# A change to a kernel

A Trainium2 kernel in raw Bass. Each change is traced through the code before it is run; then its result is given, and at the end why.

## The inputs

From the reference program:

~~~python
D_MODEL = 1024
BATCH = 1
SEQ = 512
DEPTH = 1
N_META = 16
D_MIX = 2 * D_MODEL
D_SSD = D_MIX // 2
SSD_HEAD_DIM = 64
SSD_HEADS = D_SSD // SSD_HEAD_DIM
SSD_GROUPS = 2
SSD_HEADS_PER_GROUP = SSD_HEADS // SSD_GROUPS
SSD_STATE = 128
SSD_CONV = 4
SSD_CHUNK = 256
D_XBC = D_SSD + 2 * SSD_GROUPS * SSD_STATE
D_S5 = D_MIX - D_SSD
S5_GROUP_WIDTH = 16
S5_GROUPS = D_S5 // S5_GROUP_WIDTH
S5_STATE = 64
D_FF = 4 * D_MODEL
D_IN_PROJ = D_SSD + D_XBC + SSD_HEADS + D_S5
NORM_EPS = 1e-5
DT_MIN = 0.001
DT_MAX = 0.1
_first_inputs = first_inputs
_narrow_inputs = first_inputs
DEPTH_2 = 2
CTX_LEN = 256
GRID_W = 64
CONV_DIM = 512
CONV_K = 31
NA_HEADS = 8
HEAD_DIM = 64
NA_DIM = NA_HEADS * HEAD_DIM
NA_KH_MAX = 8
NA_KW = 16
ROPE_THETA = 10000.0
FFN_DIM = 2816
FFN_CONV_K = 3
N_BRANCH = 2
EPS = 1e-6
GLU_END = 2 * CONV_DIM
QKV_END = GLU_END + 3 * NA_DIM
IN_DIM = QKV_END + N_BRANCH * D_MODEL
_drawn_inputs = setup_inputs
def setup_inputs(seed=0):
    out = dict(first_inputs(seed))
    for name, value in second_inputs(seed + 1).items():
        if name != "x":
            out[name + "_2"] = value
    return out
def setup_inputs(seed=0):
    import zlib
    import numpy as np
    out = dict(_drawn_inputs(seed))
    spreads = {}
    factors = {'lam_re': 6.675,
     'ctx_2': 2.748,
     'norm1_g_2': 8.0,
     'conv_dw_b_2': 8.0,
     'conv_ln_g_2': 8.0,
     'conv_ln_b_2': 8.0,
     'na_rpb_2': 8.0,
     'norm2_g_2': 6.392,
     'ffn_dw_b_2': 6.896,
     'final_norm_g_2': 2.837}
    for name, (base, spread) in spreads.items():
        noise = np.random.default_rng([zlib.crc32(name.encode()), seed]).standard_normal(out[name].shape)
        drawn = base * np.exp(spread * noise) if base else spread * noise
        out[name] = jnp.asarray(drawn.astype(out[name].dtype))
    for name, factor in factors.items():
        out[name] = (out[name] * factor).astype(out[name].dtype)
    return out
~~~

## The kernel

This version passes the check below. Parts that the changes do not touch are left out, as marked.

~~~python
import itertools
import math
import numpy as np
import concourse.bass as bass
import concourse.mybir as mybir
from concourse.alu_op_type import AluOpType as ALU
F32 = mybir.dt.float32
F32R = mybir.dt.float32r
ACT = mybir.ActivationFunctionType
AX = mybir.AxisListType
P = 128
DM = 1024
NT = DM // P
SEQ, N_META = 512, 16
TM = SEQ + N_META
HALF = TM // 2
# ... lines 17 to 19 left out
NCH = 5
FRONT = NCH * CHUNK - TM
S5_G, S5_H, S5_P = 64, 16, 64
LB = 8
NB = TM // LB
# ... lines 25 to 41 left out
R = 4
# ... lines 43 to 59 left out
def vec_layout():
    at = 0
    for name, n in ([("g_mix", 8), ("cw0", 12), ("cw1", 12), ("cw2", 12), ("cw3", 12), ("cb", 12),
                     ("dtb", 1), ("alog", 1), ("dskip", 8), ("g_ssd", 8), ("b_glu", 16), ("g_s5", 8),
                     ("g_mlp", 8), ("g_final", 8), ("gf2", 8), ("c", 16), ("eps5", 1), ("eps6", 1), ("halfpi", 1), ("one", 1)]
# ... lines 65 to 70 left out
NVEC = vec_layout()
CONST = {"ident": 0, "ones": 128, "ones512": 256, "tri": 384, "rot": 512, "cos": 640, "sin": 1152, "keep": 1664}
NCONST = 1664 + NCH * CHUNK
class Steps:
    def __init__(self, sem, names, first=0):
        self.sem, self.names, self.n = sem, names, len(names)
# ... lines 77 to 83 left out
    def past(self, step, i=0, back=0):
        return (i + (self.first + CREDIT - back)) * self.n + self.names.index(step) + 1
def build(nc, A, out, ud, yd, pd):
# ... lines 87 to 104 left out
    XB = NT * TM * 4
    xhi = at("xhi", [P, NT, TM], O_X, F32R)
    xlo = at("xlo", [P, NT, TM], O_X + XB, F32R)
# ... lines 108 to 117 left out
    O_V = O_C + NCONST * 4
    vec = at("vec", [P, NVEC], O_V)
# ... lines 120 to 128 left out
    ps = nc.alloc_psum_tensor("ps", [P, 8, 512], F32)
# ... lines 130 to 136 left out
    keep = cst[0:16, CONST["keep"]:CONST["keep"] + NCH * CHUNK]
    def col(name, k=0):
        return vec[:, bass.ds(VEC[name][0] + k, 1)]
    def colr(name, n, k=0):
        return vec[:, VEC[name][0] + k:VEC[name][0] + k + n]
# ... lines 142 to 149 left out
    s_cst = sem("const_landed")
# ... lines 151 to 172 left out
    def acc(s, T):
        return ps[:, 2 * s, 0:T] if T <= 512 else ps[:, 2 * s:2 * s + 2, 0:HALF]
    def flat(ap, T):
        return ap if T <= 512 else ap.rearrange("p (a b) -> p a b", a=2)
    def split_hi(act, g, i=0, rb=0):
        if g >= N_UNITS or whole(g):
            return
        s, rnd = slot(g, i, rb)
        act.wait_ge(landed[s], (raw_round(g, i, rb) + 1) * 16)
        act.wait_ge(unit_done[s], rnd + 1)
        act.activation(whi[:, s], wraw[:, s], ACT.Copy).then_inc(hi_done[s], 1)
# ... lines 184 to 194 left out
    def act_units(act, U, n, per=4):
        def body(i):
            for j in range(per):
                split_hi(act, U + j + R, i, per // R)
        loop(act, min(n, (N_UNITS - R - U) // per), body)
    def parts_of(s, T, wide):
        if not wide:
            return [(s, 0, T)]
        return [(2 * s, 0, T)] if T <= 512 else [(2 * s, 0, HALF), (2 * s + 1, HALF, TM)]
# ... lines 204 to 209 left out
    def pe_unit(pe, g, i, rb, xh, xl, T, nk=8, dual=False, wide=False, c0=0, more=None, half=None):
# ... lines 211 to 227 left out
        for kt in range(nk):
# ... lines 229 to 233 left out
        for kt in range(nk):
# ... lines 235 to 238 left out
    def pe_quad(pe, g, i, rb, xh, xl, T, nk=8, hi=None, lo=None, wide=False, c0=0, more=None, between=None, held=None, early=None):
        tail = nk - 2
        def product(j, w, x, kt, start=False, stop=False):
# ... lines 242 to 247 left out
        if whole(g):
# ... lines 249 to 256 left out
            if between:
                between()
# ... lines 259 to 268 left out
        for kt in range(tail):
# ... lines 270 to 294 left out
        if between:
            between()
# ... lines 297 to 313 left out
    NS = SA + 32 * K
    nsq = at("nsq", [P, 2, TM], NS)
    nacc = at("nacc", [P, TM], NS + 8 * TM)
    nrs = at("nrs", [P, TM], NS + 12 * TM)
    ntt = at("ntt", [P, 2, TM], NS + 16 * TM)
    nst = at("nst", [P, 2, 5], NS + 24 * TM)
    n_sq, n_acc, n_sum, n_root, n_rec, n_row, n_t, n_hi, n_lo, n_fin = (
        steps("norm_square", "sq"), steps("norm_squares_added", "acc"), steps("norm_sum", "sum"),
        steps("norm_root", "root"), steps("norm_reciprocal", "rec"), steps("norm_row", "row"),
        steps("norm_scaled", "t"), steps("norm_hi", "hi"),
# ... lines 324 to 333 left out
    def norm_add(dve, n, kt, T):
        a = nacc[:, 0:T]
        dve.wait_ge(n_sq.sem, n_sq.past("sq", squares(n) + kt))
        if kt == 0:
            if n:
                dve.wait_ge(n_sum.sem, n_sum.past("sum", n - 1))
            dve.tensor_copy(a, nsq[:, 0, 0:T]).then_inc(n_acc.sem, 1)
# ... lines 341 to 356 stand in the diff
        act.wait_ge(n_sum.sem, n_sum.past("sum", n))
        tail = T % P
        if sums is None:
            ins = act.activation(nst[:, 0, 0:R], ps[:, R:2 * R, 0:1].rearrange("p a b -> p (a b)"), ACT.Sqrt, bias=col(eps))
        elif T > P:
            ins = act.activation(nst[:, 0, 0:T // P], ps[:, sums, 0:T // P], ACT.Sqrt, bias=col(eps))
        if tail:
            ins = act.activation(nst[0:tail, 0, T // P:T // P + 1], ps[0:tail, 6, T // P:T // P + 1], ACT.Sqrt, bias=col(eps)[0:tail])
        ins.then_inc(n_root.sem, 1)
    def scaled_tile(n, kt, T):
        return ps[:, 4 + kt % 2, 0:T] if n in (NORM["l0a"], NORM["l1a"], NORM["l1b"]) else ntt[:, kt % 2, 0:T]
    def norm_hi_act(act, n, kt, T, shift=None, dst=None, one=False):
        act.wait_ge(n_t.sem, n_t.past("t", t_before[n] + kt))
        b = shift(kt) if shift else 0.0
        act.activation((x1 if one else (dst or halves(T))[0])[:, kt, 0:T], scaled_tile(n, kt, T), ACT.Identity, bias=b).then_inc(n_hi.sem, 1)
    def raw_hi_act(act, n, kt, src, g, dst):
        act.activation(dst[:, kt, 0:SEQ], src(kt), ACT.Copy, scale=g(kt)).then_inc(n_hi.sem, 1)
    def raw_row_dve(dve, n):
        r = norm_row_dve(dve, n, SEQ)
        dve.tensor_copy(nrs[:, 0:SEQ], r)
        dve.drain()
        return nrs[:, 0:SEQ]
# ... lines 379 to 381 left out
    def keep_busy(pe, bank, n):
        for _ in range(n):
            pe.matmul(ps[:, bank, 0:2 * P], ident, cst[:, 0:2 * P], start=True, stop=True)
# ... lines 385 to 395 left out
    def norm_sums_pe(pe, n, T, bank=6):
# ... lines 397 to 400 left out
    def norm_rows_pe(pe, n, T):
        pe.wait_ge(n_rec.sem, n_rec.past("rec", n))
        for j, w in token_tiles(T):
            for lo, hi in [(j * P, j * P + w)] if T <= 512 or j != 2 else [(256, 264), (264, 384)]:
                bank, at0 = (7, 0) if T <= 512 else (6, 0) if lo < HALF else (7, HALF)
                last = pe.matmul(ps[:, bank, lo - at0:hi - at0], nst[0:w, 1, j:j + 1].to_broadcast([w, P]),
                                 ident[0:w, lo - j * P:hi - j * P], start=True, stop=True)
        last.then_inc(n_row.sem, 1)
    def norm_dve(dve, n, src, T, gain, split=True, shift=None, dst=None, one=False):
        norm_rec_dve(dve, n, T)
        if split:
            norm_scale_dve(dve, n, src, T, gain, shift, dst, one)
        else:
            norm_in_place_dve(dve, n, src, T, gain)
    def norm_rec_dve(dve, n, T):
        dve.wait_ge(n_root.sem, n_root.past("root", n + (1 if n else 0)))
        tail = T % P
        if T > P:
            ins = dve.reciprocal(nst[:, 1, 0:T // P], nst[:, 0, 0:T // P])
        if tail:
# ... lines 421 to 431 stand in the diff
            dve.scalar_tensor_tensor(src(kt), src(kt), gain(kt), r, ALU.mult, ALU.mult).then_inc(n_fin.sem, 1)
        dve.drain()
    def norm_scale_dve(dve, n, src, T, gain, shift=None, dst=None, one=False, also=None):
        r = norm_row_dve(dve, n, T)
        yhi, ylo = dst or halves(T)
# ... lines 437 to 443 stand in the diff
                dve.drain()
                scaled(kt + 1)
            dve.wait_ge(n_hi.sem, n_hi.past("hi", h0 + kt))
            if not one:
                b = shift(kt) if shift else 0.0
                dve.scalar_tensor_tensor(ylo[:, kt, 0:T], t(kt), b, yhi[:, kt, 0:T].bitcast(F32),
                                         ALU.add, ALU.subtract).then_inc(n_lo.sem, 1)
# ... lines 451 to 453 left out
    NORM = {"mix": 0, "ssd": 1, "s5": 2, "mlp": 3, "c0a": 4, "final1": 5, "l0a": 6, "c0b": 7, "l0b": 8,
# ... lines 455 to 470 left out
    xin = at("xin", [P, NT, TM], O_HH)
    cin = at("cin", [P, 2, 3 + TM + 1], O_HH)
    cac = at("cac", [P, 2, TM], O_HH + 8 * (TM + 4))
    zs = at("zs", [P, NT, SEQ], O_HL)
    xbc = at("xbc", [P, XBC_TILES, NCH * CHUNK], SC + 4 * NT * TM)
    ad = at("ad", [16, 2, NCH * CHUNK], TB)
    sp1 = at("sp1", [16, 2], TB + 6144)
    adt = at("adt", [P, NCH, 2, 16], TB + 6208)
    nad = at("nad", [P, NCH, 16], TB + 6848)
    dte = at("dte", [P, NCH, 16], TB + 7168)
    dca = at("dca", [P, NCH, 16], TB + 7488)
    dtx = at("dtx", [16, TM], O_H)
    dty = at("dty", [16, TM], O_H + 2112)
# ... lines 484 to 489 left out
    def proj_pe(pe):
        loop_u = lambda base, n, T, c0=0: loop(pe, n, lambda i: [
            pe_unit(pe, base + j, i, 1, xhi, xlo, T, wide=True, c0=c0) for j in range(4)])
        pe_quad(pe, U_U, 0, 0, xhi, xlo, TM, wide=True, **normed("mix"))
        loop_u(U_U + R, 1, TM)
        pe_unit(pe, U_DT, 0, 0, xhi, xlo, TM, wide=True)
        loop_u(U_XBC, 3, TM)
        loop_u(U_Z, 2, SEQ, N_META)
    def proj_act(act):
        for m in range(NT):
# ... lines 500 to 503 left out
            act.activation(uk[:, m % 2].rearrange("p k (a c) -> p a c k", a=2),
                           ps[:, 2 * s:2 * s + 2, 0:HALF].rearrange("p a (c k) -> p a c k", k=LB), ACT.Copy).then_inc(acc_free[s], 1)
            split_hi(act, U_U + m + R)
# ... lines 507 to 510 left out
        act.activation(flat(dtx[:, :], TM), ps[0:16, 2 * s:2 * s + 2, 0:HALF], ACT.Identity, bias=col("dtb")[0:16]).then_inc(acc_free[s], 1)
        act.activation(sp1[:, 0:1], col("alog")[0:16], ACT.Exp).then_inc(s_dta.sem, 1)
        split_hi(act, U_DT + R)
# ... lines 514 to 521 left out
        for m in range(XBC_TILES):
# ... lines 523 to 525 left out
            act.activation(flat(cin[:, m % 2, 3:3 + TM], TM), acc(s, TM), ACT.Copy)
            act.wait_ge(s_xbc.sem, s_xbc.past("x", m, 2))
            act.activation(flat(cac[:, m % 2], TM), acc(s, TM), ACT.Identity, scale=col("cw3", m), bias=col("cb", m)).then_inc(acc_free[s], 1)
            split_hi(act, U_XBC + m + R)
# ... lines 530 to 532 left out
        for m in range(NT):
# ... lines 534 to 536 left out
            if m < R:
                split_hi(act, U_Z + m + R)
    def proj_dve(dve):
# ... lines 540 to 556 left out
        for m in range(XBC_TILES):
# ... lines 558 to 560 left out
            for k in range(3):
                ins = dve.scalar_tensor_tensor(o, cin[:, j % 2, k:k + TM], col(f"cw{k}", m), o, ALU.mult, ALU.add)
# ... lines 563 to 571 left out
    f_c, f_r = steps("ada_turned", "cols"), steps("ada_scalar", "rows", "ada")
# ... lines 573 to 584 left out
    def ada_rows(act, a):
        act.wait_ge(ada_used, 16 * a + 16)
        act.wait_ge(f_c.sem, f_c.past("cols", a, 1))
        for part in range(4):
            h = slice(32 * part, 32 * part + 2)
            ins = act.activation(ar[h], ps[h, 3, :], ACT.Copy)
# ... lines 591 to 593 left out
    def ada_cols(act, a):
        act.wait_ge(f_c.sem, f_c.past("cols", a))
        cols = ps[:, turned_bank(a), 0:32].rearrange("p (j a c) -> p a j c", j=4, a=4)
        act.activation(mod[:, :].rearrange("p l m c -> p (l m c)")[:, 32 * a:32 * a + 32].rearrange("p (a j c) -> p a j c", a=4, j=4),
                       cols, ACT.Copy).then_inc(f_r.sem, 1)
    def ada_turn(pe, a):
        pe.wait_ge(f_r.sem, f_r.past("rows", a))
        pe.wait_ge(f_r.sem, f_r.past("ada", a, 1))
# ... lines 602 to 606 left out
    def ada_dve(dve):
        dve.wait_ge(f_r.sem, f_r.past("ada", N_ADA // 16 - 1))
# ... lines 609 to 633 left out
    d_min, d_yv, d_xe, d_cb, d_wm, d_sv = (steps("ssd_clamped", "min"), steps("ssd_y_read", "yv"), steps("ssd_x_to_end", "xe"),
                                           steps("ssd_cb_masked", "cb"), steps("ssd_weights", "wm"), steps("ssd_state", "sv"))
# ... lines 636 to 646 left out
    def ssd_prologue_pe(pe):
        all_freed(pe, U_OUT1)
        pe.wait_ge(s_dtd.sem, s_dtd.past("dt"))
        for c in range(NCH):
# ... lines 651 to 655 left out
    def ssd_turn_pe(pe, c):
# ... lines 657 to 663 left out
        for g in range(2):
            if c < NCH - 1:
# ... lines 666 to 677 left out
    def ssd_y_pe(pe, c, g):
        i = 2 * (c - 1) + g
        pe.wait_ge(d_wm.sem, d_wm.past("wm", i))
# ... lines 681 to 694 left out
    def ssd_sums_pe(pe, c):
        pe.wait_ge(d_sq.sem, d_sq.past("sq", c - 1))
        for kt in range(NT):
            last = pe.matmul(ps[:, 4, c - 1:c], xbc[:, kt, chunk(c)], ones[:, 0:1], start=kt == 0, stop=kt == NT - 1)
        if c == NCH - 1:
            last.then_inc(n_sum.sem, 1)
    def ssd_pe(pe):
        ssd_prologue_pe(pe)
        ssd_turn_pe(pe, 0)
        for c in range(1, NCH):
            a = 16 * (c - 1)
            ada = lambda b, e: ada_pe(pe, a + b, a + e) if c < NCH - 1 else None
            ssd_rows_pe(pe, c, 0)
            ssd_rows_pe(pe, c, 1)
            if c > 1:
                ada_turn(pe, c - 2)
                ssd_y_pe(pe, c - 1, 0)
                pe.wait_ge(f_r.sem, f_r.past("ada", c - 2))
# ... lines 713 to 715 left out
            ada(0, 2)
            ssd_rows_pe(pe, c, 2)
            ada(2, 4)
            if c > 1:
                ssd_y_pe(pe, c - 1, 1)
            ssd_rows_pe(pe, c, 3)
            ada(4, 8)
# ... lines 723 to 732 stand in the diff
        i = 4 * (c - 1) + q
        act.wait_ge(d_min.sem, d_min.past("min", i))
        act.wait_ge(d_ce.sem, d_ce.past("ce", 2 * (c - 1) + q // 2, 2))
        act.activation(eb[:, heads_of(q)], ps[:, 4 + q % 2].rearrange("p (h l) -> p h l", h=4), ACT.Exp).then_inc(d_eb.sem, 1)
    def ssd_decay_act(act, c, g):
        act.wait_ge(d_min.sem, d_min.past("min", 4 * (c - 1) + 2 * g + 1))
        for h in range(8 * g, 8 * g + 8):
            last = act.activation(wd[:, c % 2, h], wd[:, c % 2, h], ACT.Exp, bias=nad[:, c, h:h + 1])
        last.then_inc(d_w.sem, 1)
    def ssd_keep_act(act, c):
# ... lines 743 to 745 left out
        act.activation(btok[:, :], ps[:, 2, 0:256].rearrange("p (a b) -> p a b", a=2), ACT.Copy).then_inc(d_bt.sem, 1)
    def ssd_state_act(act, c):
        act.wait_ge(d_sv.sem, d_sv.past("sv", c - 1))
        act.wait_ge(d_y.sem, d_y.past("y", 2 * (c - 1) - 1))
        for h in range(16):
            last = act.activation(st[:, (c + 1) % 2, h], st[:, c % 2, h], ACT.Copy, scale=dca[:, c, h:h + 1])
        last.then_inc(d_sd.sem, 1)
    def ssd_square_act(act, c):
        if c < NCH - 1:
# ... lines 755 to 758 left out
    def ssd_act(act):
        act.wait_ge(d_scal.sem, d_scal.past("scal"))
        act.activation(dte[:, :], dte[:, :], ACT.Exp)
        act.activation(dca[:, :], ps[:, 3, 256:256 + 16 * NCH].rearrange("p (c h) -> p c h", c=NCH), ACT.Exp).then_inc(d_exps.sem, 1)
        ssd_keep_act(act, 0)
        for c in range(1, NCH):
# ... lines 765 to 770 left out
            if c < NCH - 1:
                ssd_keep_act(act, c)
                ssd_state_act(act, c)
            if c < NCH - 1:
# ... lines 775 to 777 left out
            if c == NCH - 1:
                act.wait_ge(ada_used, ADA_SSD)
                for g in range(U_OUT1, U_OUT1 + R):
                    split_hi(act, g)
        for kt in range(NT):
            act.wait_ge(d_gd.sem, d_gd.past("g", 1))
            raw_hi_act(act, NORM["ssd"], kt, ysrc, g1("g_ssd"), hhi)
        ssd_square_act(act, NCH - 1)
    def ssd_pool(pool):
        def gate(c):
            pool.wait_ge(d_yv.sem, d_yv.past("yv", 2 * (c - 1) + 1))
            y = Y[:, :, chunk(c - 1)]
            pool.tensor_tensor(y, y, zs[:, :, chunk(c - 1)], ALU.mult).then_inc(d_gp.sem, 1)
        all_freed(pool, U_OUT1)
        for c in range(1, NCH):
            for g in range(2):
                i = 2 * (c - 1) + g
                pool.wait_ge(d_eb.sem, d_eb.past("eb", 4 * (c - 1) + 2 * g + 1))
# ... lines 796 to 801 stand in the diff
                pool.wait_ge(ada_used, ADA_SSD)
                for g in range(U_OUT1, U_OUT1 + R):
                    split_lo(pool, g)
            if c == 2:
                pool.wait_ge(d_ph, 1)
                for k in range(PHASES_DVE, 4):
                    s5_phases(pool, k)
# ... lines 809 to 818 left out
    def ssd_x_dve(dve, c):
# ... lines 820 to 827 left out
        if c < NCH - 1:
# ... lines 829 to 841 left out
    def ssd_dve(dve):
# ... lines 843 to 847 left out
        dve.tensor_copy(adt[:, :], ps[:, 3, 64:64 + 32 * NCH].rearrange("p (c k h) -> p c k h", c=NCH, k=2))
        dve.drain()
        dve.tensor_tensor(dte[:, :], ps[:, 3, 256:256 + 16 * NCH].rearrange("p (c h) -> p c h", c=NCH), adt[:, :, 0], ALU.subtract)
        dve.tensor_scalar(nad[:, :], adt[:, :, 0], -1.0, None, ALU.mult).then_inc(d_scal.sem, 1)
        for c in range(1, NCH):
# ... lines 853 to 865 left out
            for g in range(2):
                dve.wait_ge(d_w.sem, d_w.past("w", 2 * (c - 1) + g))
                w = wd[:, c % 2, group(g)]
                dve.tensor_tensor(w, w, cbm[:, g].unsqueeze(1).to_broadcast([P, 8, CHUNK]), ALU.mult).then_inc(d_wm.sem, 1)
            if c < NCH - 1:
                ssd_state_dve(dve, c)
        c = NCH - 1
# ... lines 873 to 879 left out
        for kt in range(NT):
            raw_lo_dve(dve, NORM["ssd"], kt, ysrc, g1("g_ssd"), hhi, hlo)
    ysrc = lambda kt: Y[:, kt]
    def add_pe(pe, U, n, xh, xl, T, nk=8, hi=None, lo=None, more=None):
        pe_quad(pe, U, 0, 0, xh, xl, T, nk, hi=hi, lo=lo, more=more)
        loop(pe, n - 1, lambda i: [pe_unit(pe, U + R + j, i, 1, xh, xl, T, nk, more=more) for j in range(4)])
    def add_unit_dve(dve, g, i, rb, m, dst, T, gate=None, other=None, r=None):
# ... lines 887 to 891 left out
        d = dst[:, m, 0:T]
# ... lines 893 to 900 left out
    def add_dve(dve, U, n, dst, T, gate=None, other=None):
        loop(dve, n, lambda i: [add_unit_dve(dve, U + j, i, 1, i * 4 + j, dst, T, gate, other) for j in range(4)])
        dve.drain()
    def add_norm_dve(dve, U, n, dst, T, gate=None):
        for m in range(NT):
            add_unit_dve(dve, U + m, 0, 0, m, dst, T, gate)
# ... lines 907 to 910 left out
    def add_norm_act(act, U, n, src, T):
        added = lambda e, kt: e.wait_ge(acc_free[(U + kt) % R], read_out(U + kt))
        root_ahead(act)
        for m in range(NT):
            split_hi(act, U + m + R)
# ... lines 916 to 967 left out
    f_tab, f_v, f_l = steps("s5_tables", "tab"), steps("s5_scan", "rot", "sp"), steps("s5_lo", "lo")
# ... lines 969 to 1061 left out
    def s5_phases(eng, c):
# ... lines 1063 to 1071 left out
        elif c == 3:
            ins.then_inc(d_pp, 1)
    def s5_load(sp, i):
        if i >= 3:
            sp.wait_ge(f_y.sem, f_y.past("y", i - 3))
        for k in range(LB):
            sp.dma_start(u3[i % 3][16 * k:16 * k + 16], ud[i].rearrange("(g h) (k c) -> k h g c", g=8, k=LB)[k]).then_inc(s_u3[i % 3], 16)
# ... lines 1079 to 1153 left out
    def s5_bat_pe(pe, i):
        pe.wait_ge(f_tab.sem, f_tab.past("tab", i))
        pe.wait_ge(f_r.sem, f_r.past("ada", max([a for k, a in ADA_END.items() if k <= i - 3], default=2)))
# ... lines 1157 to 1190 left out
    def s5_y_pe(pe, i, between):
        n = NBW - 1
        pe.wait_ge(f_v.sem, f_v.past("sp", i))
# ... lines 1194 to 1203 left out
        between()
# ... lines 1205 to 1235 left out
    def s5_bat_act(act, i):
        b = head_bank(i)
        act.wait_ge(f_hd.sem, f_hd.past("bat", i))
        for r in range(2):
            act.activation(dec[:, i % 2, r, :, 1:], s5m8[:, 4 * i:4 * i + 4].unsqueeze(2).to_broadcast([P, 4, NBW - 1]), ACT.Copy)
        act.activation(bat[:, :], ps[:, b:b + 2].rearrange("p r (q m) -> p r q m", q=4), ACT.Copy).then_inc(f_a.sem, 1)
    def s5_kernel_act(act, i):
# ... lines 1243 to 1247 left out
        if i:
            act.activation(k[:, 0], ps[0:16, b + 2].rearrange("p (q m) -> p q m", q=4), ACT.Copy)
            ins = act.activation(k[:, 1].rearrange("p (a q) m -> p a q m", a=2),
                                 ps[0:16, 6:8, 256:512].rearrange("p a (q m) -> p a q m", q=2), ACT.Copy)
        else:
            ins = act.activation(k, ps[0:16, b + 2:b + 4].rearrange("p g (q m) -> p g q m", q=4), ACT.Copy)
# ... lines 1254 to 1259 left out
    def s5_hi(act, i):
        act.wait_ge(s_yr[i], 16)
        act.activation(hhi[:, i], yf[:, i % 2], ACT.Copy).then_inc(f_h.sem, 1)
# ... lines 1263 to 1268 left out
    def s5_act(act):
# ... lines 1270 to 1274 left out
        for i in range(NT):
            if i == NT - 1:
                split_hi(act, U_GLU + 2)
# ... lines 1278 to 1290 left out
            elif i == NT - 1:
                split_hi(act, U_GLU + R - 1)
            if i:
                s5_hi(act, i - 1)
            if i == NT - 2:
                for g in range(U_GLU, U_GLU + 2):
                    split_hi(act, g)
# ... lines 1298 to 1300 left out
    def glu_hi_pe(pe, kt):
        if kt == 1:
            pe.wait_ge(f_r.sem, f_r.past("ada", N_ADA // 16 - 1))
        pe.wait_ge(f_h.sem, f_h.past("hi", kt))
    def glu_act(act):
# ... lines 1306 to 1308 left out
        src = lambda kt: s5o[:, kt]
        for m in range(NT):
            g = U_GLU + 2 * m
            split_hi(act, g + R)
# ... lines 1313 to 1316 left out
            split_hi(act, g + 1 + R)
# ... lines 1318 to 1324 left out
        norm_root_act(act, n, SEQ, "eps5")
    def glu_dve(dve):
        n, src = NORM["s5"], lambda kt: s5o[:, kt]
# ... lines 1328 to 1342 left out
    def out2_act(act):
        n = NORM["mlp"]
        added = lambda e, kt: e.wait_ge(acc_free[(U_OUT2 + kt) % R], read_out(U_OUT2 + kt))
        for m in range(NT):
            split_hi(act, U_OUT2 + m + R)
# ... lines 1348 to 1351 left out
        for kt in range(NT):
# ... lines 1353 to 1355 left out
        norm_root_act(act, n, SEQ, "eps5")
# ... lines 1357 to 1364 left out
        for kt in range(NT):
# ... lines 1366 to 1368 left out
    def raw_pe(pe, U, n, xh, xl, sums, late=None):
        pe_quad(pe, U, 0, 0, xh, xl, SEQ, early=sums, between=lambda: norm_rows_pe(pe, NORM[n], SEQ), **normed(n))
# ... lines 1371 to 1377 left out
    def raw_sums_ssd(pe):
        for c in range(1, NCH):
# ... lines 1380 to 1384 left out
    def mlp_pe(pe):
        n = NORM["mlp"]
        def chunk(c, b, last=False):
            pe_quad(pe, U_FF + 16 * b, c, 4, xah, xal, SEQ, early=None if b else lambda: norm_sums_pe(pe, n, SEQ),
                    between=None if b else lambda: norm_rows_pe(pe, n, SEQ), **normed("mlp"))
# ... lines 1390 to 1402 left out
    def mlp_act(act, context):
        act.dma_start(resc[:, :], A["ctxT"]).then_inc(s_c, 16)
        first = NORM["c0a"]
        def chunk(c):
            for m in range(8):
# ... lines 1408 to 1410 left out
                split_hi(act, U_FF + m + R, c, 4)
                act.wait_ge(m_v.sem, m_v.past("v", c * 8 + m))
                act.activation(hhi[:, m], rv[:, m % 2], ACT.Copy).then_inc(m_h.sem, 1)
                for kt in (2 * m, 2 * m + 1) if c is LAST and m < 4 else ():
                    norm_square(act, first, kt, context.src, CTX, lambda e, kt: e.wait_ge(s_c, 16))
            if c is not LAST:
                for m in range(8):
                    split_hi(act, U_FF + 8 + m + R, c, 4)
        loop(act, LAST, chunk)
        chunk(LAST)
        norm_root_act(act, first, CTX, "eps6")
        for m in range(R):
            split_hi(act, N_B1 - 8 + m + R)
        for kt in range(NT):
            norm_hi_act(act, first, kt, CTX, context.modv(0), one=True)
# ... lines 1426 to 1428 left out
        norm_root_act(act, NORM["final1"], SEQ, "eps5")
    def mlp_dve(dve, context):
# ... lines 1431 to 1457 left out
        norm_scale_dve(dve, first, context.src, CTX, context.gain(0), context.modv(0), one=True)
# ... lines 1459 to 1501 left out
    class Pass:
        def __init__(self, key, layer, lat, U):
# ... lines 1504 to 1522 left out
            self.c_a, self.c_p = s("conv_a", "sq0", "sq1", "sq2", "sq3", "root", passes=1), s("conv_p", "mu", "var", "row", passes=1)
# ... lines 1524 to 1534 left out
        def src(self, kt):
            return self.res[:, kt, 0:self.T]
        def gain(self, k):
            return lambda kt: gm[:, self.l, k, kt, self.ci:self.ci + 1]
# ... lines 1539 to 1564 left out
    def kv_act(act, p, then):
        n = then.norm(0)
        for kt in range(NT):
            norm_square(act, n, kt, then.src, then.T, SUMS[then.key + "a"])
        for j in range(4):
            s, rnd = slot(p.U + j)
            act.wait_ge(unit_done[s], rnd + 2)
            act.activation(kctx[:, j], ps[:, s, 0:p.T], ACT.Copy).then_inc(acc_free[s], 1)
            if j == 0:
                norm_root_act(act, n, then.T, "eps6")
            split_hi(act, p.U + j + R)
        for j in range(4):
# ... lines 1577 to 1579 left out
            act.activation(gv[:, j], ps[:, s, 0:p.T], ACT.Copy).then_inc(acc_free[s], 1)
            split_hi(act, g + R)
            for kt in ((0, 1), (2, 3), (4,), (5, 6, 7))[j]:
                norm_hi_act(act, n, kt, then.T, then.modv(0))
    def kv_dve(dve, p, then):
        n = then.norm(0)
        for kt in range(NT):
            norm_add(dve, n, kt, then.T)
        norm_rec_dve(dve, n, then.T)
        norm_scale_dve(dve, n, then.src, then.T, then.gain(0), then.modv(0))
# ... lines 1590 to 1619 left out
        for kt in range(NT):
# ... lines 1621 to 1623 left out
        for kt in range(NT):
# ... lines 1625 to 1670 left out
    def values_pe(pe, p, n):
# ... lines 1672 to 1674 left out
        if j == 0:
# ... lines 1676 to 1678 left out
            elif hp:
# ... lines 1680 to 1691 left out
    def mix_pe(pe, p):
        xh = whole_of(p, xah)
        if p.one:
            pe_quad(pe, p.U, 0, 0, xh, xal, p.T, between=lambda: norm_sums_pe(pe, NORM["final1"], SEQ), **normed(p.key + "a"))
            norm_rows_pe(pe, NORM["final1"], SEQ)
        elif p.l == 0:
# ... lines 1698 to 1734 left out
    def evac_act(act, p, g):
# ... lines 1736 to 1739 left out
        if k == "gate":
            if h % 4 == 0:
                act.wait_ge(p.a_pv.sem, p.a_pv.past("values", h // 4 * p.nj + p.nj - 1))
            act.activation(gt[:, h, 0:p.T], a, ACT.Sigmoid if g >= p.U + 30 else ACT.Copy).then_inc(acc_free[s], 1)
        elif k == "v":
            if h:
                act.wait_ge(p.x_v.sem, p.x_v.past("done", 3 * h - 1 if p.lat else h - 1))
            act.activation(bycol(vraw[:, 0:p.T]) if p.lat else vraw[:, 0:p.T], grid(a) if p.lat else a, ACT.Copy).then_inc(acc_free[s], 1)
        elif p.lat:
# ... lines 1749 to 1751 left out
            act.activation(raw[:, i], a, ACT.Copy, scale=DH ** -0.5 if k == "q" else 1.0).then_inc(acc_free[s], 1)
        else:
            o = heads[h][0][:, 0:p.T] if k == "q" else kctx[:, h]
            act.activation(o, a, ACT.Copy, scale=DH ** -0.5 if k == "q" else 1.0).then_inc(acc_free[s], 1)
        split_hi(act, g + R)
    def copied_act(act, p, n):
        act.wait_ge(p.a_turn.sem, p.a_turn.past("turned", n))
        act.wait_ge(p.a_pv.sem, p.a_pv.past("values", n, 1))
        act.activation(pT[:, :, 0:p.W], ps[:, 6:8, 0:p.W], ACT.Copy).then_inc(p.a_pt.sem, 1)
    def exps_act(act, p, n):
        hp, j = divmod(n, p.nj)
        act.wait_ge(p.a_max.sem, p.a_max.past("max", n))
        if p.lat and hp < 3:
            act.dma_start(biasb[:, j], A["attn_bias"][p.l, hp + 1][:, :, j]).then_inc(s_bias[j], 16)
# ... lines 1766 to 1770 left out
    def scale_act(act, p, n):
        c = 2 * (n % 2)
        act.wait_ge(p.a_rec.sem, p.a_rec.past("rec", n))
        for h in range(2):
            x = pex[:, h, 0:p.W]
            ins = act.activation(x, x, ACT.Copy, scale=sm[:, 2, c + h:c + h + 1])
        ins.then_inc(p.a_sc.sem, 1)
    def out_hi_act(act, p, hp):
        src, o = ps[:, 2, 0:p.T], whole_of(p, hhi)[:, 4 + hp, 0:p.T]
        act.wait_ge(p.a_pv.sem, p.a_pv.past("values", hp * p.nj + p.nj - 1))
        act.activation(grid(o) if p.lat else o, bycol(src) if p.lat else src, ACT.Copy).then_inc(p.o_a.sem, 1)
# ... lines 1782 to 1784 left out
    def mix_act(act, p):
        T = p.T
        for m in range(4):
            g = p.U + 2 * m
            split_hi(act, g + R)
# ... lines 1790 to 1793 left out
            split_hi(act, g + 1 + R)
        if p.lat:
            for j in range(4):
                act.dma_start(biasb[:, j], A["attn_bias"][p.l, 0][:, :, j]).then_inc(s_bias[j], 16)
# ... lines 1798 to 1829 left out
        for m in range(4):
# ... lines 1831 to 1836 left out
            act.activation(hhi[:, m, 0:T], cn[:, m, 0:T], ACT.Copy).then_inc(p.c_h.sem, 1)
# ... lines 1838 to 1885 left out
        src, o, h = ps[:, 2, 0:p.T], hlo[:, 4 + hp, 0:p.T], hhi[:, 4 + hp, 0:p.T].bitcast(F32)
# ... lines 1887 to 1896 left out
    def mix_dve(dve, p):
        T, l = p.T, p.l
# ... lines 1899 to 1921 left out
        for n in range(p.N + 2):
            if n < p.N:
# ... lines 1924 to 1926 left out
                elif p.lat:
# ... lines 1928 to 1953 left out
        dve.wait_ge(p.c_a.sem, p.c_a.past("root"))
        dve.reciprocal(lst[:, 1, 0:T // P], lst[:, 0, 0:T // P]).then_inc(p.c_r.sem, 1)
        dve.wait_ge(p.c_p.sem, p.c_p.past("row"))
# ... lines 1957 to 1975 left out
        T, l = p.T, p.l
# ... lines 1977 to 1997 left out
        def product(g, w, x, kt, start=False, stop=False):
# ... lines 1999 to 2038 left out
        for kt in range(2):
# ... lines 2040 to 2083 left out
    def merge_act(act, p, then=None):
# ... lines 2085 to 2088 left out
        split_hi(act, p.U + 36 + R)
        for m in range(NT):
            if m + 1 < NT:
                split_hi(act, p.U + 37 + m + R)
            act.wait_ge(p.m_v.sem, p.m_v.past("v", m))
            act.activation(mhi[:, m, 0:p.T], merged(p, m), ACT.Copy).then_inc(p.m_h.sem, 1)
    def merge_dve(dve, p, then=None):
        T = p.T
# ... lines 2097 to 2122 left out
    def ffn_pe(pe, p, q):
        for U, D, t0, n in ffn_units(p):
# ... lines 2125 to 2129 left out
            elif not t0:
# ... lines 2131 to 2136 left out
            elif q:
# ... lines 2138 to 2150 left out
        for kt in range(nk):
# ... lines 2152 to 2158 left out
        pe_quad(pe, D, 0, 0, h2hi, h2lo, T, nk, more=(hi, lo), **ready)
# ... lines 2160 to 2165 left out
    def last_down_act(act, D):
# ... lines 2167 to 2169 left out
        for j in range(R):
            split_hi(act, D + j + R)
# ... lines 2172 to 2176 left out
        for kt in range(NT):
            norm_square(act, n, kt, c1.src, CTX, added)
        split_hi(act, U_KV)
        norm_root_act(act, n, CTX, "eps6")
        for kt in range(NT):
            norm_hi_act(act, n, kt, CTX, c1.modv(0), (xkhi, xklo))
            if kt == 3:
                split_hi(act, U_KV + 1)
        split_hi(act, U_KV + 2)
        split_hi(act, U_KV + 3)
    def last_down_dve(dve, D, p, q):
# ... lines 2188 to 2195 left out
        for kt in range(NT):
# ... lines 2197 to 2200 left out
        norm_scale_dve(dve, n, c1.src, CTX, c1.gain(0), c1.modv(0), (xkhi, xklo), also=lambda kt: add(1) if kt == 2 else add(2) if kt == 5 else None)
        add(3)
        dve.drain()
    def out_latent_pe(pe, p, q):
# ... lines 2205 to 2215 left out
        keep_busy(pe, 7, 4)
# ... lines 2217 to 2219 left out
    def out_latent_act(act, p, q):
        for kt in range(NT):
            norm_square(act, q.norm(1), kt, q.src, q.T, SUMS["c0b"])
        norm_root_act(act, q.norm(1), q.T, "eps6")
        for m in range(R):
            split_hi(act, p.U + 44 + m + R)
        for kt in range(NT):
            norm_hi_act(act, q.norm(1), kt, q.T, q.modv(3), (xchi, xclo))
        added = lambda e, kt: e.wait_ge(acc_free[(p.U + 44 + kt) % R], read_out(p.U + 44 + kt))
        for m in range(NT):
            if m >= R:
                split_hi(act, p.U + 44 + m + R)
            norm_square(act, p.norm(1), m, p.src, p.T, added)
        norm_act(act, p.norm(1), p.T, "eps6", True, p.modv(3), sums=7)
    def out_latent_dve(dve, p, q):
        for kt in range(NT):
# ... lines 2236 to 2239 left out
        norm_scale_dve(dve, q.norm(1), q.src, q.T, q.gain(1), q.modv(3), (xchi, xclo))
# ... lines 2241 to 2245 left out
        norm_dve(dve, p.norm(1), p.src, p.T, p.gain(1), True, p.modv(3))
    def ffn_act(act, p, q):
        T, l = p.T, p.l
        W = T + CTX if q else T
        f, gated, h = (f2, g2, h2hi) if q else (fa, fs[:, :, 1], hhi)
        for U, D, t0, n in ffn_units(p):
            def hi(m):
                act.wait_ge(p.f_v.sem, p.f_v.past("h", t0 + m))
                act.activation(h[:, m, 0:W], gated[:, m % 2, 0:W], ACT.Copy).then_inc(p.f_h.sem, 1)
            for m in range(n):
                t, j = t0 + m, m % 2
                for k, name in enumerate("ag"):
# ... lines 2258 to 2267 left out
                    split_hi(act, g + R)
# ... lines 2269 to 2276 left out
            elif p.after is None or t0 + n < FF2_TILES:
# ... lines 2278 to 2280 left out
    def ffn_dve(dve, p, q):
        T, l = p.T, p.l
        W = T + CTX if q else T
        f, gated, h, hl = (f2, g2, h2hi, h2lo) if q else (fa, fs[:, :, 1], hhi, hlo)
        for U, D, t0, n in ffn_units(p):
# ... lines 2286 to 2312 left out
            elif p.after is None or t0 + n < FF2_TILES:
# ... lines 2314 to 2324 left out
    def out_context_act(act, p, then):
        n = then.norm(0)
        norm_root_act(act, n, then.T, "eps6")
        for kt in range(NT):
            norm_hi_act(act, n, kt, then.T, then.modv(0))
        for m in range(R, NT):
            split_hi(act, p.U + 44 + m + R)
    def out_context_dve(dve, p, then):
# ... lines 2333 to 2337 left out
        norm_scale_dve(dve, n, then.src, then.T, then.gain(0), then.modv(0), also=lambda kt: add(R + kt // 2) if kt % 2 else None)
    def norm_all(eng, p, k):
        name = p.key + "ab"[k]
        n = NORM[name]
        shift = p.modv(3 * k)
        def act_part(act):
# ... lines 2344 to 2346 left out
            norm_act(act, n, p.T, "eps6", True, shift, dst=(xkhi, xklo) if p.key == "c1" else None, sums=None if name == "l1b" else 6)
        def dve_part(dve):
# ... lines 2349 to 2351 left out
            norm_dve(dve, n, p.src, p.T, p.gain(k), True, shift, dst=(xkhi, xklo) if p.key == "c1" else None)
        return {"act": act_part, "pe": lambda pe: norm_pe(pe, n, p.T), "dve": dve_part}[eng]
    with nc.Block() as block:
        @block.sync
        def _(sp):
            sp.dma_start(pm[:, 0:3], A["s5_lam"]).then_inc(s_5in, 16)
            for h in range(4):
                sp.dma_start(xin[:, 2 * h:2 * h + 2], A["x0T"][:, 2 * h:2 * h + 2]).then_inc(s_in[h], 16)
            def load(g, row, i=0, rb=0):
                s = g % R
                if whole(g - R):
                    sp.wait_ge(unit_done[s], slot(g, i, rb)[1] + 1)
                elif g >= R:
                    sp.wait_ge(lo_done[s], freed_round(g, i, rb))
                sp.dma_start(wraw[:, s], A["stream"][row]).then_inc(landed[s], 16)
            def segment(g, row, n):
# ... lines 2368 to 2373 stand in the diff
            sp.dma_start(cst[:, 256:], A["consts"][:, 256:]).then_inc(s_more, 16)
            segment(R, R, U_OUT1 - R)
            sp.wait_ge(e_pv.sem, e_pv.past("kept"))
            sp.wait_ge(e_pa.sem, e_pa.past("mag"))
            sp.dma_start(pd, kept[:, :]).then_inc(s_kept, 16)
            segment(U_OUT1, U_OUT1, R)
            def unit_worked(sp, g):
                s, rnd = slot(g)
                sp.wait_ge(unit_done[s], rnd + 2)
            def load_ada(u):
                s, rnd = ada_slot(u)
                if u == ADA_SSD:
                    sp.wait_ge(ada_used, ADA_SSD)
                if u < RA:
                    unit_worked(sp, U_Z + R + (s - U_Z) % R)
                elif u < ADA_SSD or u >= ADA_SSD + RA:
                    sp.wait_ge(ada_used, u - RA + 1)
                else:
                    unit_worked(sp, U_OUT1 + R + (s - U_OUT1) % R)
                sp.dma_start(wada[:, s], A["w_ada"][u]).then_inc(ada_landed[s], 16)
# ... lines 2394 to 2396 left out
            sp.wait_ge(s_kept, 16)
            sp.wait_ge(n_lo.sem, n_lo.past("lo", 2 * NT - 1))
            sp.wait_ge(d_sq.sem, d_sq.past("sq", NCH - 2))
            sp.dma_start(ks[:, :], pd).then_inc(s_back, 16)
            sp.dma_start(cc5[:, :], A["s5_bc"][:, 2:4]).then_inc(s_5c, 16)
            sp.wait_ge(n_sum.sem, n_sum.past("sum", NORM["ssd"]))
            sp.dma_start(d5[:, :], A["s5_d"]).then_inc(s_5c, 16)
            for b in range(2):
                sp.wait_ge(s_uw[b], 16 * (NT // 2))
            for i in range(2):
                s5_load(sp, i)
            for i in range(NT):
# ... lines 2409 to 2411 left out
                if i + 2 < NT:
                    s5_load(sp, i + 2)
# ... lines 2414 to 2417 left out
            s5_y_out(sp, NT - 1)
            s5_y_back(sp, NT - 1)
# ... lines 2420 to 2424 left out
            for j in range(8):
                load(U_KV + j, N_B1 + N_LAYER + 8 + 3 * (j % 4) + 1 + j // 4)
            segment(U_KV + 8, N_B1 + N_LAYER, N_LAYER)
            for kt in range(0, NT, 2):
                sp.wait_ge(n_fin.sem, n_fin.past("fin", NT + kt + 1))
                sp.dma_start(out[:, kt:kt + 2], res[:, kt:kt + 2]).then_inc(s_out, 16)
            sp.wait_ge(s_out, 16 * (NT // 2))
# ... lines 2432 to 2442 stand in the diff
            raw_pe(pe, U_OUT1, "ssd", hhi, hlo, lambda: raw_sums_ssd(pe), lambda: s5_first_pe(pe))
            s5_pe(pe)
            add_pe(pe, U_GLU, 4, hhi, hlo, SEQ, hi=lambda pe, kt: glu_hi_pe(pe, kt),
                   lo=lambda pe, kt: pe.wait_ge(f_l.sem, f_l.past("lo", kt)))
            raw_pe(pe, U_OUT2, "s5", xah, xal, lambda: norm_sums_pe(pe, NORM["s5"], SEQ))
            keep_busy(pe, 5, 4)
            mlp_pe(pe)
            for p in passes:
# ... lines 2451 to 2460 left out
                elif p.l == 0:
                    out_latent_pe(pe, p, passes[0])
                    ffn_pe(pe, p, passes[0])
                else:
                    add_pe(pe, p.U + 44, 2, mhi, mlo, p.T, hi=lambda pe, kt: pe.wait_ge(p.m_h.sem, p.m_h.past("hi", kt)),
                           lo=lambda pe, kt: pe.wait_ge(p.m_l.sem, p.m_l.past("lo", kt)))
                    keep_busy(pe, 5, 6)
                    norm_last_sums_pe(pe, p.norm(1), p.T)
                    norm_rows_pe(pe, p.norm(1), p.T)
                    keep_busy(pe, 6, 2)
                    ffn_pe(pe, p, None)
            keep_busy(pe, 5, 3)
            norm_last_sums_pe(pe, NORM["final2"], SEQ)
            norm_rows_pe(pe, NORM["final2"], SEQ)
# ... lines 2475 to 2489 stand in the diff
            ssd_act(act)
            act.dma_start(res[:, :], A["x0T"][:, :, N_META:]).then_inc(s_x, 16)
            norm_root_act(act, NORM["ssd"], SEQ, "eps5", 4)
            act_units(act, U_OUT1, 1)
            s5_act(act)
            glu_act(act)
            out2_act(act)
            mlp_act(act, passes[0])
            for p in passes:
# ... lines 2499 to 2505 left out
                elif p.l == 0:
# ... lines 2507 to 2512 left out
            norm_act(act, NORM["final2"], SEQ, "eps6", split=False, sums=None)
        @block.vector
        def _(dve):
            s5_param_dve(dve)
            for kt in range(NT):
                norm_add(dve, NORM["mix"], kt, TM)
            dve.wait_ge(s_cst, 32)
            norm_dve(dve, NORM["mix"], lambda kt: xin[:, kt], TM, g1("g_mix"))
# ... lines 2521 to 2542 left out
            for p in passes:
# ... lines 2544 to 2550 left out
                elif p.l == 0:
# ... lines 2552 to 2557 left out
            norm_dve(dve, NORM["final2"], rsrc, SEQ, g1("gf2"), split=False)
# ... lines 2559 to 2589 left out
def consts():
# ... lines 2591 to 2610 left out
    c[0:16, CONST["keep"]:] = np.arange(NCH * CHUNK) % CHUNK != 0
# ... lines 2612 to 2670 left out
def packed_vectors(a):
# ... lines 2672 to 2687 left out
    v[:, VEC["eps5"][0]] = 1e-5
# ... lines 2689 to 2720 left out
def arrays_of(a):
# ... lines 2722 to 2728 left out
    out = {
        "x0T": fm(h0), "ctxT": fm(a["ctx_2"][0]), "vecs": packed_vectors(a), "consts": consts(),
# ... lines 2731 to 2734 left out
def kernel(**inputs):
# ... lines 2736 to 2739 left out
    A = {k: nc.dram_tensor(k, v.shape, F32, kind="ExternalInput").ap() for k, v in arrays.items()}
    out = nc.dram_tensor("outT", (P, NT, SEQ), F32, kind="ExternalOutput").ap()
    ud = nc.dram_tensor("s5_u", (NT, P, TM), F32, kind="Internal").ap()
    yd = nc.dram_tensor("s5_y", (2, P, SEQ), F32, kind="Internal").ap()
    pd = nc.dram_tensor("s5_p", (P, S5_KEPT), F32, kind="Internal").ap()
    build(nc, A, out, ud, yd, pd)
# ... lines 2746 to 2748 left out
~~~

## The check

Each version is built for the chip and then run in the instruction-level simulator with its race detector on. The run must end, and the outputs must be finite and agree with the reference within bounds. A version can fail by a data race, a semaphore race, a deadlock, NaN or inf, wrong values, a read of memory that it has not written, or a refusal by the build. The simulator fills memory that was never written with NaN and refuses most reads of bytes that still belong to an earlier tile.

## Change 1, to the kernel above

~~~diff
--- before.py
+++ after.py
@@ -341,16 +341,23 @@
         else:
             dve.drain()
             dve.tensor_tensor(a, a, nsq[:, kt % 2, 0:T], ALU.add).then_inc(n_acc.sem, 1)
-    def norm_act(act, n, T, eps, split=True, shift=None, dst=None, sums=6, one=False, between=None):
+    def norm_act(act, n, T, eps, split=True, shift=None, dst=None, sums=6, one=False):
         norm_root_act(act, n, T, eps, sums)
-        if between:
-            between()
-        if T > 512:
-            act.wait_ge(n_row.sem, n_row.past("row", n))
-            act.activation(flat(nrs[:, 0:T], T), ps[:, 6:8, 0:HALF], ACT.Copy).then_inc(n_root.sem, 1)
         if split:
             for kt in range(NT):
                 norm_hi_act(act, n, kt, T, shift, dst, one)
+    def norm_first_act(act):
+        n = NORM["mix"]
+        norm_root_act(act, n, TM, "eps5")
+        for g in range(R - 1):
+            split_hi(act, g)
+        for kt in range(NT):
+            norm_hi_act(act, n, kt, TM)
+            if kt == 0:
+                act.wait_ge(n_row.sem, n_row.past("row", n))
+                act.activation(flat(nrs[:, 0:TM], TM), ps[:, 6:8, 0:HALF], ACT.Copy).then_inc(n_root.sem, 1)
+            elif kt == 1:
+                split_hi(act, R - 1)
     def root_ahead(act):
         act.activation(ahead[:, 0:1], col("eps6"), ACT.Sqrt)
     def norm_root_act(act, n, T, eps, sums=6):
@@ -421,11 +428,8 @@
             ins = dve.reciprocal(nst[0:tail, 1, T // P:T // P + 1], nst[0:tail, 0, T // P:T // P + 1])
         ins.then_inc(n_rec.sem, 1)
     def norm_row_dve(dve, n, T):
-        if T > 512:
-            dve.wait_ge(n_root.sem, n_root.past("root", 1))
-            return nrs[:, 0:T]
         dve.wait_ge(n_row.sem, n_row.past("row", n))
-        return ps[:, 7, 0:T]
+        return ps[:, 7, 0:T] if T <= 512 else ps[:, 6:8, 0:HALF]
     def norm_in_place_dve(dve, n, src, T, gain):
         r = norm_row_dve(dve, n, T)
         for kt in range(NT):
@@ -437,7 +441,11 @@
         h0 = hi_before[n]
         t = lambda kt: scaled_tile(n, kt, T)
         def scaled(kt):
-            dve.scalar_tensor_tensor(t(kt), src(kt), gain(kt), r, ALU.mult, ALU.mult).then_inc(n_t.sem, 1)
+            if T <= 512 or kt < 2:
+                dve.scalar_tensor_tensor(flat(t(kt), T), flat(src(kt), T), gain(kt), r, ALU.mult, ALU.mult).then_inc(n_t.sem, 1)
+                return
+            dve.wait_ge(n_root.sem, n_root.past("root", 1))
+            dve.scalar_tensor_tensor(t(kt), src(kt), gain(kt), nrs[:, 0:T], ALU.mult, ALU.mult).then_inc(n_t.sem, 1)
         scaled(0)
         for kt in range(NT):
             if kt + 1 < NT:
@@ -723,10 +731,10 @@
             if c == 1:
                 ssd_state_pe(pe, 0)
             ssd_turn_pe(pe, c)
-            ada(8, 12)
+            ada(8, 14)
             if c < NCH - 1:
                 ssd_state_pe(pe, c)
-            ada(12, 16)
+            ada(14, 16)
         for g in range(2):
             ssd_y_pe(pe, NCH - 1, g)
     def ssd_grow_act(act, c, q):
@@ -796,6 +804,8 @@
                 pool.wait_ge(d_y.sem, d_y.past("y", i, 2))
                 pool.tensor_tensor(ce[:, group(g)], eb[:, group(g)], xbc[:, 10 + g, chunk(c)].unsqueeze(1).to_broadcast([P, 8, CHUNK]),
                                    ALU.mult).then_inc(d_ce.sem, 1)
+            if c == NCH - 1:
+                pool.wait_ge(d_wm.sem, d_wm.past("wm", 2 * (NCH - 1) - 1))
             if c > 1:
                 gate(c - 1)
             if c == NCH - 1:
@@ -2368,6 +2378,7 @@
                 loop(sp, n // R, lambda i: [load(g + j, i * R + (row + j), i, 1) for j in range(R)])
                 for j in range(n - n % R, n):
                     load(g + j, row + j)
+            sp.dma_start(vec[:, :], A["vecs"]).then_inc(s_cst, 16)
             for g in range(R):
                 load(g, g)
             sp.dma_start(bin5[:, :], A["s5_bc"][:, 0:2]).then_inc(s_5b, 16)
@@ -2432,11 +2443,11 @@
         @block.tensor
         def _(pe):
             pe.wait_ge(s_cst, 32)
-            keep_busy(pe, 5, 6)
+            keep_busy(pe, 5, 4)
             norm_sums_pe(pe, NORM["mix"], TM)
-            keep_busy(pe, 5, 4)
+            keep_busy(pe, 5, 1)
             norm_rows_pe(pe, NORM["mix"], TM)
-            keep_busy(pe, 5, 4)
+            keep_busy(pe, 5, 3)
             proj_pe(pe)
             ssd_pe(pe)
             keep_busy(pe, 5, 4)
@@ -2475,15 +2486,12 @@
         @block.scalar
         def _(act):
             act.dma_start(cst[:, 0:256], A["consts"][:, 0:256]).then_inc(s_cst, 16)
-            act.dma_start(vec[:, :], A["vecs"]).then_inc(s_cst, 16)
             s5_exp_act(act)
             for kt in range(NT):
                 norm_square(act, NORM["mix"], kt, lambda kt: xin[:, kt], TM, lambda e, kt: e.wait_ge(s_in[kt // 2], 16))
             act.wait_ge(s_cst, 32)
             root_ahead(act)
-            for g in range(2):
-                split_hi(act, g)
-            norm_act(act, NORM["mix"], TM, "eps5", between=lambda: [split_hi(act, g) for g in (2, 3)])
+            norm_first_act(act)
             s5_sin_act(act)
             act.activation(cs[:, :], colr("c", 16).rearrange("p (k c) -> p k c", c=2), ACT.Silu).then_inc(s_cs, 1)
             proj_act(act)
~~~

### Trace

1. The diff in order.
 - `norm_act` loses `between` and its T > 512 copy of PSUM banks 6 and 7 into `nrs`. The new `norm_first_act` does root, splits of units 0 to 2, hi tile 0, the `nrs` copy, hi tile 1, then the split of unit 3.
 - `norm_row_dve` returns `ps[:, 6:8, 0:HALF]` for T = 528.
 - `scaled` reads that row for kt 0 and 1, and `nrs` from kt 2.
 - `ssd_pe`: the ada ranges change from 8-12, 12-16 to 8-14, 14-16.
 - `ssd_pool`: a `d_wm` wait is added at c = NCH - 1.
 - The `vec` DMA moves from the scalar queue to sync, still on `s_cst`.
 - `keep_busy` counts become 4, 1, 3 in bank 5.
 - The scalar block calls `norm_first_act`.

2. Who else used the removed code? `between` was given only by the mix call among the printed callers, and T > 512 occurs only for mix, since every other printed norm has T of SEQ or less. The copy is retained in `norm_first_act`, with its wait on `n_row`.

3. `n_root` values. `norm_root_act` for mix increments to 1 and the copy to 2. `norm_rec_dve` for n = 0 waits for `past("root", 0)`. `scaled(2)` waits for `past("root", 1)`, which is the copy. For n = 1 the wait is `past("root", 2)`, the third increment. The sequence is unchanged.

4. Does a cycle exist in the first norm?
 - DVE: scaled(0) (t0), drain, scaled(1) (t1), wait hi0, lo0, drain, scaled(2) after the copy.
 - ACT: wait t0, hi0, wait row, copy, wait t1, hi1, split unit 3, wait t2.
 - t0 and t1 need only the row from PE, and the copy needs hi0 in front of it, which needs t0. So scaled(2) is reached. Middle trip kt = 4 waits on an `n_root` value already met. Last trip kt = 7 issues no further scale. No cycle.

5. Is the row ready for DVE directly? `norm_row_dve` executes `dve.wait_ge(n_row.sem, n_row.past("row", n))`. In `norm_rows_pe` the increment is on the last matmul, and the Trainium skill's tensor engine page says that MATMULs complete in program order. The ranges (0,128), (128,256), (256,264), (264,384), (384,512), (512,528) fill bank 6 columns 0..263 and bank 7 columns 0..263. Every read column is written.

6. Operand shapes. `flat` turns `ntt[:, kt % 2, 0:528]` and `xin[:, kt]` into [128, 2, 264], and the row is [128, 2, 264]. There is one PSUM tensor input (the row), and the output is SBUF float32. The two-PSUM-input restriction is respected. For T = 512 `flat` returns its argument, and the old form results.

7. WAR on `ntt`. scaled(2) overwrites slot 0. The DVE queue has already passed `n_hi` for tile 0 and issued lo0, followed by `dve.drain()`. Slot 1 is handled the same way by hi1 before scaled(3). Closed.

8. Can PE overwrite banks 6 and 7 while the row is still read? The first quad is wide: unit j uses banks 2j and 2j+1, so unit 3 starts in banks 6 and 7. Hi tile 0 is now published before the ACT copy and possibly before scaled(1) finishes, so the `n_hi` of tile 0 alone no longer protects them. Unit 3, however, needs `whi[:, 3]`, written by `split_hi(act, R - 1)` after hi1. ACT is FIFO, so its `hi_done[3]` follows the copy. Hi1 waited for t1, so scaled(1), the last DVE reader of the row in PSUM, is complete too. The low-part product needs the split weight as well. The inner lines of `pe_quad` are left out, but a read of `whi` slot 3 must follow `hi_done[3]`. Units 0 to 2 touch banks 0 to 5 only, with no row reader. The late fourth split closes the hazard.

9. Does delaying that split stall ACT? It needs landed weights and the initial credit in `unit_done[3]`, and neither depends on the quad. PE may block on unit 3 without holding up t1 or hi1. Closed.

10. ACT copy against scaled(1): both only read banks 6 and 7. ACT waits for t0 and the row, DVE for the row; nothing orders the two. The PSUM page warns that even reads by two engines in one bank and quadrant collide on hardware. No data dependency is broken: neither writes those bytes. In time, scaled(1) starts just after scaled(0) and its drain, while the copy stands behind hi0. Hi0 lasts about 186 + 0.833 × 528 = 626 ns; scaled(1) lasts about (120 + 528) / 0.96 = 675 ns. The overlap is small or nil, but not excluded by a wait. This stays an open risk as a bank conflict.

11. `s_cst`. Two DMAs still add 16 each, now from two queues. The printed waits are for 32, the full sum, so the order of landing does not matter. `vec` has its writer under the same name. `s5_exp_act` runs before ACT's wait on 32, as it did before, so the move gives it no less protection: earlier the DMA was also unawaited there. Its body is left out.

12. `keep_busy` writes columns 0..255 of bank 5 on PE only, and the first unit 2 matmul in banks 4 and 5 follows on the same engine. Lower counts remove only padding.

13. Ada ranges. For each c the covered set is 0-2, 2-4, 4-8, 8-14, 14-16: all sixteen once. ADA loads wait on `ada_used` or on finished units, so units 12 and 13 depend on DMA and earlier ada uses, not on `ssd_state_pe`. The state matmuls come two units later, and nothing printed in the ada loads waits for them.

14. Pool wait. At c = 4, `past("wm", 7)`; DVE emits i = 2 × 3 + 1 = 7 there, so the value exists. It needs `d_w` 7 from ACT decay, which needs `d_min` 7, and the pool `ce` products for i = 6, 7 already precede the wait. Could wm 7 depend on gate(3), now held? The printed weight loop waits only on `d_w`. The last gate still follows `yv`. Lines before it in DVE and ACT are left out; no printed wait shows a dependence on `d_gp`.

15. Weighing. The riskiest new access is the direct DVE read of banks 6 and 7 after hi0 is released; `hi_done[3]`, issued behind the copy and hi1, closes it against PE. The remaining doubt is the unordered pair of reads in step 10, then the pool wait. No certain failure appears, and the forecast is a pass.

Verdict before the run: it passes the check (chance of passing: 70 in 100).

### Result

The version failed with a data race.

~~~text
PsumBankConflict: PSUM bank conflict (core 0): DVE READ(ps) and the earlier Activation READ(ps) both use PSUM bank 6, partitions 0-31, and nothing orders them: the earlier instruction is Activation instruction #20 and engine DVE is only synchronized with Activation instructions through #15.
Prior Instruction I-13564 : ACT Activation wait:S[norm_row]>=5 out=[dt.float32@nrs_72_set:[[528, 128], [1, 528]]] in=[dt.float32@ps_set+3072:[[4096, 128], [512, 2], [1, 264]], 0, 1, 0] func=ActivationFunctionType.Copy  update:S[norm_root]++1
Current Instruction I-17213 : DVE TensorScalarPtr out=[dt.float32@ntt_73_set+528:[[1056, 128], [1, 528]]] in=[dt.float32@xin_75_set+528:[[4224, 128], [1, 528]], dt.float32@vec_64_set+1:[[906, 128], [1, 1]], dt.float32@ps_set+3072:[[4096, 128], [512, 2], [1, 264]]] op0=AluOpType.mult reverse0=False op1=AluOpType.mult reverse1=False apply_transpose=False is_tensor_scalar_addr=False is_scalar_tensor_tensor=True is_tensor_tensor_scan=False negate_second_output=False  update:S[norm_scaled]++1
~~~

## Trying a fix

Step 10 found this pair: Activation #20 is the `nrs` copy, which waits only for `norm_row`, and I-17213 is `scaled(1)`, whose engine knows Activation through #15. Both read bank 6. The copy needs a wait for t1, keeping both direct reads.

~~~diff
--- before.py
+++ after.py
@@ -356,4 +356,5 @@
             if kt == 0:
                 act.wait_ge(n_row.sem, n_row.past("row", n))
+                act.wait_ge(n_t.sem, n_t.past("t", t_before[n] + 1))
                 act.activation(flat(nrs[:, 0:TM], TM), ps[:, 6:8, 0:HALF], ACT.Copy).then_inc(n_root.sem, 1)
             elif kt == 1:
~~~

The copy now follows `scaled(1)`, and hi tile 0 already put it behind `scaled(0)`, so both DVE reads of the row are ordered. No cycle arises: t1 needs only the row and t0, while `scaled(2)` is the first to need the copy. `hi_done[3]` still follows the copy and t1. Remaining doubt lies in the new pool wait and the moved ada units, whose surroundings are partly left out and which this failure may have hidden. Chance of passing: 85 in 100.

The patched version passed the check.

The run confirms that the wait for t1 removes the reported conflict and exposes no second fault; the patched version was not run on a chip. The patch cures the fault: both direct DVE reads stay. It gives up any overlap of the copy with `scaled(1)`. Placing the copy behind hi tile 1, which waits for t1 already, would give the same order without a new line, untested here.

## Why change 1 failed

The rule is in the message and in the Trainium skill's PSUM page: ScalarE and VectorE accesses to one bank and quadrant must not coincide, and two reads count as well. Before the change, `norm_row_dve` waited for `past("root", 1)` and returned `nrs`, so DVE did not read these banks in the first norm. On a chip the harm, error 1004 and mostly wrong data, would come whenever the two reads overlap.

The trace in hindsight. Step 10 found the exact pair, wrote "nothing orders the two", and then played it down: "The overlap is small or nil". Step 15 turned that into "No certain failure appears". The assumption was that the check depends on overlap in time. A missing order is enough, as the check's own mention of a race detector suggests.

The timing did not exclude an overlap either. By the step's own figures, hi0 and `scaled(1)` both start after t0, hi0 takes about 626 ns and `scaled(1)` about 675 ns, so the copy can begin before `scaled(1)` ends.



Step 3's values 1 and 2 leave out the credit; the message shows `norm_row` waiting for 5 on the first pass. The relative order is right. Step 13's "For each c" holds only for c below NCH - 1: at c = NCH - 1 the `ada` lambda calls nothing. Step 14 names a wrong index: at c = 4 and g = 1 `ssd_decay_act` waits for `d_min.past("min", 4 * (c - 1) + 2 * g + 1)`, which is index 15, not 7. Neither slip bears on the failure. Step 14's doubt about the Pool wait was no fault in the check: the patched version keeps that wait and passed.

To carry over. When a change adds or moves an engine's access to PSUM, read or write, look for what orders it against every access by another engine to the same bank and quadrant, reads included. An unordered pair found there fails this check, whatever the estimated durations.
